# A change to a kernel

A Trainium2 kernel in Tile. Each change is traced through the code before it is run; then its result is given, and at the end why.

## The inputs

From the reference program:

~~~python
D_MODEL = 1024
BATCH = 1
SEQ = 1024
DEPTH = 1
N_MEM = 256
RWKV_HEAD = 64
RWKV_WIDTH = D_MODEL
RWKV_HEADS = RWKV_WIDTH // RWKV_HEAD
DECAY_LORA = 64
AAA_LORA = 64
VRES_LORA = 32
RWKV_GN_EPS = 64e-5
CONV_WIDTH = D_MODEL
CONV_KERNEL = 31
LN_EPS = 1e-5
MEM_HEADS = 4
MEM_WIDTH = D_MODEL
MEM_HEAD_DIM = MEM_WIDTH // MEM_HEADS
N_BRANCH = 3
RMS_EPS = 1e-6
SHIFT_SIZES = (RWKV_WIDTH, RWKV_WIDTH, RWKV_WIDTH, DECAY_LORA, AAA_LORA)
REST_SIZES = (RWKV_WIDTH, 2 * CONV_WIDTH, CONV_WIDTH, MEM_WIDTH, MEM_WIDTH, N_BRANCH * D_MODEL)
RWKV_SHIFT = sum(SHIFT_SIZES)
N_IN = RWKV_SHIFT + sum(REST_SIZES)
_first_inputs = first_inputs
_narrow_inputs = first_inputs
DEPTH_2 = 2
GLA_HEADS = 4
GLA_DK = 32
GLA_DV = 64
GLA_RANK = 16
GLA_GATE_TEMP = 16.0
DIFF_HEADS = 4
DIFF_HD = 64
DIFF_DV = 2 * DIFF_HD
HGRN_HEADS = 4
HGRN_DK = 64
HGRN_DV = 64
CHUNK = 16
Q_BLOCK = 128
ROPE_THETA = 10000.0
EPS = 1e-6
F_FLOOR = 1e-30
GLA_W = GLA_HEADS * GLA_DV
IN_W = sum(IN_SIZES)
def setup_inputs(seed=0):
    out = dict(first_inputs(seed))
    for name, value in second_inputs(seed + 1).items():
        if name != "x":
            out[name + "_2"] = value
    return out
def setup_inputs(seed=0):
    import zlib
    import numpy as np
    out = dict(_drawn_inputs(seed))
    spreads = {}
    factors = {'norm_pre_2': 2.986,
     'norm_post_2': 6.221,
     'gla_wa2_fwd_2': 7.369,
     'gla_ba_fwd_2': 8.0,
     'gla_wa2_bwd_2': 7.09,
     'gla_ba_bwd_2': 8.0,
     'gla_norm_2': 8.0,
     'diff_lq1_2': 8.0,
     'diff_lk1_2': 8.0,
     'diff_lq2_2': 6.663,
     'diff_lk2_2': 8.0,
     'diff_norm_2': 8.0,
     'hgrn_lb_logits_2': 7.618,
     'hgrn_norm_2': 8.0}
    for name, (base, spread) in spreads.items():
        noise = np.random.default_rng([zlib.crc32(name.encode()), seed]).standard_normal(out[name].shape)
        drawn = base * np.exp(spread * noise) if base else spread * noise
        out[name] = __import__('jax').numpy.asarray(drawn.astype(out[name].dtype))
    for name, factor in factors.items():
        out[name] = (out[name] * factor).astype(out[name].dtype)
    return out
~~~

## The kernel

This version passes the check below. Parts that the changes do not touch are left out, as marked.

~~~python
import math
from collections import deque
from contextlib import ExitStack, nullcontext
import numpy as np
import concourse.bass as bass
import concourse.tile as tile
from concourse import mybir
F32 = mybir.dt.float32
R32 = mybir.dt.float32r
BF16 = mybir.dt.bfloat16
U8 = mybir.dt.uint8
AF = mybir.ActivationFunctionType
ALU = mybir.AluOpType
# ... lines 14 to 28 stand in the diff
         ("b_proj_conv", 8), ("g_mem_norm", 8), ("g_final", 8), ("norm_pre_2", 16), ("norm_post_2", 16)]
VOFF, _o = {}, 0
for _n, _w in _VECS:
    VOFF[_n] = _o
# ... lines 33 to 38 left out
def _consts():
    C = {}
    p = np.arange(128)
# ... lines 42 to 55 left out
    C["rst"] = np.tile((t != 0) * 1.0, (128, 8))
    for h in (1, 2, 4, 8, 16, 32):
        C[f"blk{h}"] = ((s[:, None] // (2 * h) == t[None, :] // (2 * h)) & (s[:, None] // h != t[None, :] // h)) * 1.0
    C["eps"] = np.tile(np.array([1e-6, 64e-5, 1e-5, 8 * math.log(2.0), 0, 0, 0, 0]), (128, 1))
# ... lines 60 to 66 left out
NCONST = _o
def _rope():
# ... lines 69 to 71 left out
    p = np.arange(128) % 64
    fr = p % 16 + 16 * (p // 32)
    sg = np.where(p % 32 < 16, -1.0, 1.0)
    return np.ascontiguousarray(np.stack([np.cos(ang)[fr], sg[:, None] * np.sin(ang)[fr]], 1).astype(np.float32))
def pack(inp):
    f = np.ascontiguousarray
    A = {}
    A["consts"] = f(np.concatenate([a for a in _C.values()], axis=1).astype(np.float32))
    A["xT"] = f(inp["x"][0].T.reshape(8, 128, 1024).transpose(1, 0, 2))
    A["memT"] = f(inp["mem"][0].T.reshape(8, 128, 256).transpose(1, 0, 2))
    def ctiles(w):
        n = w.shape[1] // 128
        return f(w.reshape(8, 128, n, 128).transpose(2, 1, 0, 3))
# ... lines 85 to 91 stand in the diff
    cols.append(inp["w_dw"][0].reshape(31, 8, 128).transpose(2, 1, 0).reshape(128, 248))
    gh = (np.array([0, 2, 1, 3])[:, None] * 32 + np.arange(32)[None, :]).reshape(-1)
    cols.append(inp["gla_ba_fwd_2"][:, gh].T)
    cols.append(inp["gla_ba_bwd_2"][:, gh].T)
    cols.append(np.concatenate([inp["gla_norm_2"]] * 2, axis=1).T)
    cols.append(inp["diff_norm_2"].T)
    cols.append(np.concatenate([inp["hgrn_norm_2"]] * 2, axis=1).T)
    cols.append(inp["hgrn_lb_logits_2"].reshape(4, 128).T)
    cols.append(np.concatenate([inp["diff_lq1_2"], inp["diff_lq2_2"]], axis=1).T)
    cols.append(np.concatenate([inp["diff_lk1_2"], inp["diff_lk2_2"]], axis=1).T)
    A["vecs"] = f(np.concatenate(cols, axis=1))
    w2 = inp["w_in_2"]
    rp = np.concatenate([np.arange(0, 16), np.arange(32, 48), np.arange(16, 32), np.arange(48, 64)])
# ... lines 105 to 120 left out
class Stream:
    def __init__(self, tc, items):
        self.tc, self.q, self.g = tc, deque(items), None
    def burst(self, n=1):
        while n and (self.g or self.q):
            if self.g is None:
                self.g = self.q.popleft()()
            if self.g is None or next(self.g, True):
                self.g = None
            else:
                n -= 1
    def feed(self, n, late=0):
        with self.tc.high_priority(offset=-late):
            while n > 0 and (self.g or self.q):
                if self.g is None:
                    self.g = self.q.popleft()()
                for _ in self.g or ():
                    pass
                self.g = None
                n -= 1
    def reach(self, left):
        while len(self.q) > left or (len(self.q) == left and self.g):
            self.burst()
# ... lines 144 to 150 stand in the diff
    def C(self, n):
        o, w = COFF[n]
        return self.const[:, o:o + w]
    def V(self, n, j=0):
        o = VOFF[n] + j
        return self.vecs[:, o:o + 1]
    def act(self, out, in_, func=AF.Copy, **kw):
        with self.tc.issue_after(self.one_table) if self.one_table and func in (AF.Ln, AF.Exp) else nullcontext():
            self.nc.scalar.activation(out=out, in_=in_, func=func, **kw)
    def tt(self, out, a, b, op, eng=None):
        (eng or self.nc.vector).tensor_tensor(out=out, in0=a, in1=b, op=op)
    def mul(self, out, a, b, eng=None):
        self.tt(out, a, b, ALU.mult, eng)
    def stt(self, out, a, s, b, op0, op1):
        self.nc.vector.scalar_tensor_tensor(out=out, in0=a, scalar=s, in1=b, op0=op0, op1=op1)
    def ts(self, out, a, s1, s2, op0=ALU.mult, op1=ALU.add, eng=None):
        (eng or self.nc.vector).tensor_scalar(out=out, in0=a, scalar1=s1, scalar2=s2, op0=op0, op1=op1)
    def lo(self, out, src, hi, eng=None):
        self.tt(out, src, hi.bitcast(F32), ALU.subtract, eng)
    def put(self, o, sl, src, eng=None):
        self.act(o[0][:, sl], src)
        self.lo(o[1][:, sl], src, o[0][:, sl], eng)
    def wtile(self, src, ks=range(8), keep=None):
# ... lines 174 to 185 left out
    def mm3(self, ps, w, act, sl, ks=range(8), ends=None):
        first, last = (0, 7) if ends is None else ends
        for k in ks:
            (hi, lo), (ah, al) = w[k], act[k]
            for i, (l, r) in enumerate(((hi, ah), (hi, al), (lo, ah))):
                self.mm(ps, l, r[:, sl], k == first and i == 0, k == last and i == 2)
# ... lines 192 to 194 left out
    def mm(self, out, lhsT, rhs, start=True, stop=True):
        self.pin(self.nc.tensor.matmul(out, lhsT=lhsT, rhs=rhs, start=start, stop=stop))
    def tr(self, out, in_):
        self.pin(self.nc.tensor.transpose(out, in_, self.C("ident")))
    def mm2(self, out, lhsT, rhs, start=True, stop=True):
        for h in HEADS:
            self.mm(out[h], lhsT[h], rhs[h], start, stop)
    def build(self, upto=("rwkv", "comb", "layer0", "out0", "layer1", "out1")):
        nc, tc = self.nc, self.tc
        with ExitStack() as es:
            self.cp = es.enter_context(self.tpool(name="cp", bufs=1))
            self.wp = es.enter_context(self.tpool(name="wp", bufs=3))
            self.dr = es.enter_context(self.tpool(name="dr", bufs=1, space=DRAM))
            self.const = self.cp.tile([128, NCONST], F32, name="const")
            nc.sync.dma_start(out=self.const, in_=self.A["consts"])
            self.vecs = self.cp.tile([128, NVEC], F32, name="vecs")
            nc.sync.dma_start(out=self.vecs, in_=self.A["vecs"])
            for n in ("d_rwkv", "d_x", "d_y"):
                setattr(self, n, self.dr.tile([8, 128, 1024], F32, name=n))
            self.stg = es.enter_context(self.tpool(name="st", bufs=3))
            self.omu = self.derived("mu_shift", 0, 25, -1.0, 1.0)
            self.hw0 = self.derived("w0", 0, 16, 0.5, 0.0)
# ... lines 217 to 224 stand in the diff
                if "rwkv" in upto:
                    self.rwkv()
                if "comb" in upto:
                    self.combine()
# ... lines 229 to 233 left out
    def start(self, main):
        nc = self.nc
        with (self.tpool(name="nx", bufs=1) as p, self.tpool(name="nxp", bufs=1, space=PSUM) as pp,
              self.tpool(name="nxm", bufs=1, side="right") as pr, self.tpool(name="nxq", bufs=2, space=PSUM) as pm):
# ... lines 238 to 241 left out
            for k in range(8):
# ... lines 243 to 245 left out
                sq = p.tile([128, 1024], F32, tag="sq", bufs=2, name="sq")
                self.act(sq, x, AF.Square)
                for h, sl in self.halves():
                    self.mm(ss[h], self.C("ones"), sq[:, sl], k == 0, k == 7)
            rs = p.tile([128, 1024], F32, name="rs")
            for h, sl in self.halves():
                self.act(rs[:, sl], ss[h], AF.Ln, bias=self.eps(0), scale=1.0 / 1024)
            self.act(rs, rs, AF.Exp, scale=-0.5)
            self.one_table = None
            for h, sl in self.halves():
                for k in range(8):
                    t = xs[k][:, sl]
                    self.stt(t, t, self.V("g_norm", k), rs[:, sl], ALU.mult, ALU.mult)
# ... lines 259 to 268 stand in the diff
        return t
    def eps(self, i):
        o, _ = COFF["eps"]
        return self.const[:, o + i:o + i + 1]
    def spill(self, name):
# ... lines 274 to 287 stand in the diff
                self.nc.sync.dma_start(out=dst[:, sl], in_=t)
            yield
    def staged(self):
        return self.stg.tile([128, 512], F32, tag="st", name="st")
    def p_shift(self, j, dst=None, out=None):
        mu, om = self.V("mu_shift", j), self.omu[:, j:j + 1]
        last = self.stg.tile([128, 1], F32, tag="last", name="last", bufs=2)
        def evac(h, sl, ps):
            t = self.staged() if out is None else out[:, sl]
            self.act(t, ps, scale=om)
            self.stt(t[:, 1:512], ps[:, 0:511], mu, t[:, 1:512], ALU.mult, ALU.add)
# ... lines 299 to 304 left out
    def p_silu(self, w, dst):
        def evac(h, sl, ps):
            t = self.staged()
            self.act(t, ps, AF.Tanh, scale=0.5)
            self.stt(t, t, 1.0, ps, ALU.add, ALU.mult)
            return t
        return self.project(w, evac, dst)
    def p_silu_le(self, w, dst, halves=(0, 1)):
        def evac(h, sl, ps):
# ... lines 314 to 316 left out
            self.act(t, t, AF.Ln, bias=self.C("ones")[:, 0:1])
            self.stt(t, ps, 0.0, t, ALU.min, ALU.subtract)
            self.act(t, t, AF.Exp)
# ... lines 320 to 331 stand in the diff
        def evac(h, sl, ps):
            x, sw = self.staged(), self.staged()
            self.act(x, ps, scale=scale)
            self.nc.vector.stream_shuffle(out=sw, in_=x, mask=[(i + 16) % 32 for i in range(32)])
            self.mul(sw, sw, self.rot[1][:, sl], eng=self.nc.gpsimd)
            self.mul(x, x, self.rot[0][:, sl], eng=self.nc.gpsimd)
            self.tt(x, x, sw, ALU.add)
            return x
        return self.project(w, evac, dst)
    def p_glu(self, i, dst):
        ts = []
        def gate(h, sl, ps):
            t = self.staged()
            self.act(t, ps, AF.Tanh, scale=0.5, bias=self.hbg[:, i:i + 1])
            self.ts(t, t, 0.5, 0.5)
            ts.append(t)
        def evac(h, sl, ps):
            self.stt(ts[h], ps, self.V("b_glu", i), ts[h], ALU.add, ALU.mult)
# ... lines 350 to 429 stand in the diff
        src = self.D[f"u{i}"]
        if h == 0:
            nc.gpsimd.memset(u[:, 0:30], 0.0)
            nc.sync.dma_start(out=u[:, 30:542], in_=src[:, 0:512])
            self.spill(f"uc{i}")
        else:
            nc.sync.dma_start(out=u, in_=src[:, 482:1024])
        acc = p1.tile([128, 512], F32, tag="uacc", name="uacc")
        self.act(acc, u[:, 0:512], AF.Identity, scale=self.V("w_dw", 31 * i), bias=self.V("b_dw", i))
        acg = p1.tile([128, 512], F32, tag="uacg", name="acg")
        for j in range(31 - GT, 31):
            t = acg if j == 31 - GT else p1.tile([128, 512], F32, tag="ut", name="ut")
            self.ts(t, u[:, j:j + 512], self.V("w_dw", 31 * i + j), None, ALU.mult, ALU.bypass, eng=nc.gpsimd)
            if t is not acg:
# ... lines 444 to 449 stand in the diff
        yield lambda: self.p_shift(24, self.spill("lora"))
        for pr in range(8):
# ... lines 452 to 481 stand in the diff
        c = f32("c")
        nc.vector.tensor_tensor_scan(out=c, data0=self.C("rst"), data1=sg, initial=0.0, op0=ALU.mult, op1=ALU.add)
        E1 = p1.tile([128, 8, 65], F32, tag="E1", name="E1")
        ecm = p2.tile([128, 8], F32, tag="ecm", name="ecm")
        c3 = ch(c)
# ... lines 487 to 492 stand in the diff
        ei = d
        self.act(ei, d, AF.Exp, scale=KAP)
# ... lines 495 to 580 stand in the diff
                self.mm2(xps[:, 256 + i * 64:256 + i * 64 + 64], bk[:, 1, i], Vst[:, n])
                self.mm2(yvp[:, i * 64:i * 64 + 64], Vst[:, n], MM[:, i, 1])
# ... lines 583 to 596 stand in the diff
        nc.vector.tensor_copy(out=T16, in_=self.C("i16").rearrange("p (o c) -> p o c", o=1).to_broadcast([128, 8, 16]))
        for s in range(15):
            w = 15 - s
            B = p2.tile([128, 8, 16], F32, tag="B", name="B")
            nc.vector.stream_shuffle(out=B[:, :, 0:w], in_=N16[:, :, s + 1:16], mask=[s] * 16 + [16 + s] * 16)
# ... lines 602 to 640 stand in the diff
            S = S1
        for n in range(8):
            q, i = divmod(n, 4)
            AR, X, gKV = U["AR"][q][:, i], U["X"][q][:, i], U["KV"][q][:, i]
            if n % 2 == 0:
                c2 = self.chp.tile([128, 2, 256], F32, tag="ch", name="ch")
# ... lines 647 to 672 stand in the diff
    def unit_post(self, U):
        pr, sl, bv, ys = U["pr"], U["sl"], U["bv"], U["ys"]
        f32 = lambda tag, pool: pool.tile([128, 512], F32, tag=tag, name=tag)
        sq = f32("xc", self.rp)
# ... lines 677 to 682 stand in the diff
        self.act(ys, ys, AF.Identity, scale=self.V("gn_g", pr), bias=self.V("gn_b", pr))
        self.tt(bv, bv, ys, ALU.add)
        g = f32("xc", self.rp)
        self.nc.sync.dma_start(out=g, in_=self.D[f"g{pr}"][:, sl])
        self.stt(bv, bv, 0.5, g, ALU.mult, ALU.mult)
        if pr == 7:
            self.put(self.hT[pr], sl, bv)
        else:
            self.nc.sync.dma_start(out=self.d_rwkv[pr, :, sl], in_=bv)
    def halves(self):
        return [(h, slice(h * 512, h * 512 + 512)) for h in range(2)]
    def split_in(self, src, o, sl):
# ... lines 695 to 706 left out
        for h, sl in self.halves():
# ... lines 708 to 731 left out
        for _ in self.branch_tile(*args):
            pass
    def combine(self):
        nc, tc = self.nc, self.tc
        with ExitStack() as es:
            ob = es.enter_context(self.tpool(name="ob", bufs=1, side="right"))
            self.fl = es.enter_context(self.tpool(name="bfl", bufs=2, space=PSUM))
            OB = [(ob.tile([128, 1024], R32, name=f"oh{j}"), ob.tile([128, 1024], R32, name=f"ol{j}")) for j in range(8)]
            with self.tpool(name="b2", bufs=2) as p2:
# ... lines 741 to 746 left out
                fill = Stream(tc, [lambda j=j: self.branch_tile(p2, 1, j, OB, self.A["w_proj_conv"], None) for j in range(8)])
# ... lines 748 to 757 left out
    def mem_norm(self, pr, p, pp):
# ... lines 759 to 763 left out
        sq = p.tile([128, 8, 256], F32, name="msq")
# ... lines 765 to 769 left out
        self.act(rs, rs, AF.Exp, scale=-0.5)
# ... lines 771 to 775 left out
    def mem_kv(self, i, mT, pp):
        j, v = divmod(i, 2)
        hd, e = divmod(j, 2)
        for n, shape in (f"mk{j}", [128, 256]), (f"mv{hd}", [128, 2, 256]):
            if n not in self.D:
                self.D[n] = self.dr.tile(shape, F32, name=n)
        w = self.wtile(self.A["w_mem_kv"][8 * v + j])
        ps = pp.tile([128, 512], F32, tag="mp", name="ps")
# ... lines 784 to 788 left out
        if v:
            tp = pp.tile([128, 512], F32, tag="mt", name="tp")
# ... lines 791 to 799 left out
    def mem(self, pool, O, burst, start):
        nc = self.nc
        p1, p2 = pool("m1", 1), pool("m2", 2)
        mmp, scp, ptp = pool("mmm", 2, space=PSUM), pool("msc", 2, space=PSUM), pool("mpt", 2, space=PSUM)
# ... lines 804 to 846 left out
        def split(pt):
            PT = []
# ... lines 849 to 854 left out
        def values(hd, sl, vm, PT):
            for e in range(2):
                t = self.staged()
                nc.sync.dma_start(out=t, in_=self.D[f"mg{2 * hd + e}"][:, sl])
                ap = mmp.tile([128, 512], F32, tag="mm", name="ap")
                es_ = slice(e * 128, e * 128 + 128)
                n = 0
                for m in range(2):
                    for l, r in ((0, 0), (0, 1), (1, 0)):
                        self.mm(ap, vm[:, l, m, es_], PT[m][r], n == 0, n == 5)
                        n += 1
                self.stt(t, ap, 0.5, t, ALU.mult, ALU.mult)
                self.put(O[2 * hd + e], sl, t)
        turns, outs = deque(), deque()
        self.pinned = True
        for i in range(32 + 3):
            if i < 32:
                hd, h, tt = i // 8, i // 4 % 2, i % 4
# ... lines 873 to 890 left out
        self.pinned = False
    def conv_ln(self, cl, sp):
# ... lines 893 to 895 left out
        for h, sl in self.halves():
            U, acc = [], f32("acc")
# ... lines 898 to 908 left out
            for j in range(8):
                self.tt(U[j], U[j], mean, ALU.subtract)
                sq = acc if j == 0 else f32("sq", bufs=2)
# ... lines 912 to 930 left out
    def boundary(self, p2, sp, wout, Y, T, l, wk=None):
# ... lines 932 to 937 left out
        for t0, t1 in ((0, 512), (512, 1024)) if l != 1 else CUT:
# ... lines 939 to 941 left out
            for j in range(8):
# ... lines 943 to 960 left out
                for i in range(2 if l is None else 1):
                    sq = acc[i] if j == 0 else tile_("sq")
# ... lines 963 to 965 left out
            def rstd(a, name, scale=None):
# ... lines 967 to 969 left out
                src = st
                if scale is not None:
                    self.mul(r, st, scale)
                    self.mul(r, r, scale)
                    src = r
# ... lines 975 to 984 left out
            else:
                a = tile_("acc1", bufs=1) if l == 0 else None
                for j in range(8):
# ... lines 988 to 993 left out
                    if l == 0:
                        sq = a if j == 0 else tile_("sq")
# ... lines 996 to 1013 left out
    def layer_stream(self, l):
        W = self.A["w_in_2"][l]
        P = lambda j, n, **kw: lambda **hs: self.p_func(W[j], self.spill(f"{n}_{l}"), **kw, **hs)
        S = lambda j, n: lambda **hs: self.p_silu_le(W[j], self.spill(f"{n}_{l}"), **hs)
# ... lines 1018 to 1027 left out
        for hd in range(4):
            for n, j, sc in (("q", DQ, 0.125), ("k", DK, 1.0)):
                yield lambda j=j + hd, n=f"d{hd}{n}_{l}", sc=sc: self.p_rope(W[j], self.spill(n), sc)
            yield P(DV + hd, f"d{hd}v")
    def load(self, pool, name, sl=slice(0, 1024), tag=None):
        t = pool.tile([128, sl.stop - sl.start], F32, tag=tag or name, name="ld")
        self.nc.sync.dma_start(out=t, in_=self.D[name][:, sl])
        return t
# ... lines 1036 to 1056 left out
        self.act(r, st, AF.Ln, scale=inv, bias=self.eps(0))
        self.act(r, r, AF.Exp, scale=-0.5)
# ... lines 1059 to 1065 left out
        self.one_table = ld.ins
# ... lines 1067 to 1088 left out
        for h, sl in self.halves():
            x = self.diff_load(f"{hd}v", l, sl)
            tp = psum.tile([128, 512], F32, tag=tag, name="tp")
# ... lines 1092 to 1146 left out
                D = p2.tile([128, 4, 8], F32, tag="D", name="D")
# ... lines 1148 to 1182 left out
    def p_ga(self, l, halves=(0, 1)):
# ... lines 1184 to 1188 left out
        r3 = raw[:, 0:256].rearrange("p (k c) -> p k c", k=8)
# ... lines 1190 to 1193 left out
        dst = [self.spill(f"s0z{d}_{l}") for d in range(2)]
# ... lines 1195 to 1226 left out
            def burst():
                if next(count) % SKIP:
                    stream.burst()
# ... lines 1230 to 1262 left out
        rows = [self.dr.tile([128, 512], F32, name=f"sv{n}_{l}") for n in range(8)]
        self.D[f"sv_{l}"] = rows
        def tile(n):
            ts_ = slice(n * 128, n * 128 + 128)
            ps = self.fl.tile([128, 512], F32, tag="fl", name="ps")
            for k in range(8):
                (hi, lo), (ah, al) = w[k], self.hT[k]
                for i, (a, b) in enumerate(((ah, hi), (al, hi), (ah, lo))):
                    self.mm(ps, a[:, ts_], b, k == 0 and i == 0, k == 7 and i == 2)
                if k == 3:
                    yield
            t = self.staged()
            self.act(t, ps)
            nc.sync.dma_start(out=rows[n], in_=t)
            yield
# ... lines 1278 to 1281 left out
        self.act(e, e, AF.Exp, scale=-1.0)
        self.act(e, e, AF.Ln, bias=self.C("ones")[:, 0:1])
        return e
    def scan_prep(self, i, l, lb):
# ... lines 1286 to 1292 left out
        I = dict(i=i, G=G, cells=[(slice(64 * e + g * dk, 64 * e + g * dk + dk), e, g) for g in range(G) for e in range(2)])
# ... lines 1294 to 1311 left out
        I.update(q=ld("q", 4), k=k, g=g)
# ... lines 1313 to 1335 left out
    def scan_levels(self, I, burst):
        nc = self.nc
        p1, p2 = self.s1, self.s2
        G, cells, q, (kf, kb), (gf, gb) = I["G"], I["cells"], I["q"], I["k"], I["g"]
        T = lambda tag, pool: pool.tile([128, 1024], F32, tag=tag, name=tag)
        AT = [T(f"AT{g}", p1) for g in range(G)]
# ... lines 1342 to 1386 left out
        I.update(AT=AT, tots=tots)
    def scan_out(self, I, l, nw, burst):
        nc = self.nc
        p1, p2 = self.s1, self.s2
# ... lines 1391 to 1463 left out
    arrays, aps = {}, {}
    for name, a in packed.items():
        arrays[f"in_{name}_dram"] = a
        aps[name] = nc.dram_tensor(f"in_{name}_dram", a.shape, mybir.dt.from_np(a.dtype), kind="ExternalInput").ap()
# ... lines 1468 to 1473 left out
~~~

## The check

Each version is built for the chip and then run in the instruction-level simulator with its race detector on. The run must end, and the outputs must be finite and agree with the reference within bounds. A version can fail by a data race, a semaphore race, a deadlock, NaN or inf, wrong values, a read of memory that it has not written, or a refusal by the build. The simulator fills memory that was never written with NaN and refuses most reads of bytes that still belong to an earlier tile. Tile gives a tile its slot at its first write; tiles of one tag take their slots in the order in which the code first writes them, while other ready work may be reordered; a deadlock over slots is found when the kernel is built. The race detector takes semaphore waits and drains, with what follows from them, as order. Queue order serves between TensorE's matmuls and transposes, except in the row-tile case below; on another engine it does not order a compute instruction's write after an earlier compute instruction's read, whatever the distance. It also counts as data races, when nothing orders them, two engines on one PSUM bank and 32-partition quadrant, reads included; two matmuls from different row tiles of one tiling mode into one bank and quadrant; and two Pool instructions in which different Q7 cores both read or both write the same 16 partitions, the cores being counted from each operand's start partition. A wait on an engine's compute instruction covers its earlier compute instructions. Most reads of SBUF or PSUM bytes last written under another tensor's name are refused, padding included.

## Change 1, to the kernel above

~~~diff
--- before.py
+++ after.py
@@ -14,15 +14,17 @@
 AX = mybir.AxisListType
 PSUM = bass.MemoryType.PSUM
 DRAM = bass.MemoryType.DRAM
-LATE = 100
 PREP = 200
-KV, MB, TAIL, U0, HB = 4, 2, 5, 13, 1
+KV, MB = 4, 2
+STEPS, LEAD, LEAD_IN = 24, 9, 72
 FIRST, SKIP, PV = 6, 14, 5
 RL, CUT = 2, ((0, 512), (512, 768), (768, 1024))
 GT = 11
 NEED = 10
 LAST = (0, 1, 6, 7, 2, 3, 4, 5)
 HEADS = (slice(0, 64), slice(64, 128))
+GRAM = (1, 0, 0, 1, 1, 1, 1, 1, 1, 1, 1, 1, 1, 1, 1, 1, 1, 0, 1, 0, 1, 0, 1, 0)
+PREP_AT = (9, 11, 13, 15, 17, 19)
 KAP = math.exp(-0.5)
 _VECS = [("g_norm", 8), ("mu_shift", 25), ("w0", 8), ("a0", 8), ("k_k", 8), ("k_a", 8), ("r_k", 8),
          ("gn_g", 8), ("gn_b", 8), ("b_glu", 16), ("b_dw", 8), ("ln_g", 8), ("ln_b", 8),
@@ -85,7 +87,10 @@
     A["w_in"] = ctiles(inp["w_in"][0])
     for n in ("w_proj_rwkv", "w_proj_conv", "w_proj_mem", "w_out", "w_mem_kv"):
         A[n] = ctiles(inp[n][0])
-    A["w_up"] = f(np.concatenate([inp["w_decay_up"][0], inp["w_aaa_up"][0]], axis=0))
+    up = np.zeros((128, 8, 2, 128), np.float32)
+    up[0:64, :, 0] = inp["w_decay_up"][0].reshape(64, 8, 128)
+    up[64:128, :, 1] = inp["w_aaa_up"][0].reshape(64, 8, 128)
+    A["w_up"] = f(up.reshape(128, 2048))
     cols = []
     for n, w in _VECS:
         cols.append(inp[n].reshape(w, 128).T)
@@ -144,7 +149,7 @@
 class Kern:
     def __init__(self, tc, A, out):
         self.tc, self.nc, self.A, self.out = tc, tc.nc, A, out
-        self.pinned, self.one_table, self.wlo_g = False, None, False
+        self.pinned, self.one_table, self.wlo_g, self.step = False, None, False, 4
         self.D = {}
     def tpool(self, **kw):
         return self.tc.tile_pool(reuse_waits="tile", **kw)
@@ -217,8 +222,6 @@
             self.oka = self.derived("k_a", 0, 8, -1.0, 1.0)
             self.hbg = self.derived("b_glu", 8, 8, 0.5, 0.0)
             self.hln = self.derived("ln_g", 0, 16, 0.5, 0.0)
-            self.z16 = self.cp.tile([1, 128], BF16, name="z16")
-            nc.vector.memset(self.z16, 0.0)
             with self.tpool(name="hp", bufs=1) as hp:
                 self.hT = [(hp.tile([128, 1024], R32, name=f"hh{k}"), hp.tile([128, 1024], R32, name=f"hl{k}"))
                            for k in range(8)]
@@ -259,10 +262,12 @@
                     self.put(self.hT[k], sl, t, nc.vector if h else nc.gpsimd)
             kv = Stream(self.tc, [lambda j=j: self.mem_kv(j, mT, pm) for j in range(16)])
             kv.feed(KV)
+            n = 0
             while kv.q:
                 main.feed(1)
                 kv.feed(2)
-            main.feed(17 - (17 - KV) // 2)
+                n += 1
+            main.feed(LEAD - n)
     def derived(self, name, j, n, a, b):
         t, o = self.cp.tile([128, n], F32, name="c_" + name), VOFF[name] + j
         self.ts(t, self.vecs[:, o:o + n], a, b)
@@ -274,14 +279,14 @@
         if name not in self.D:
             self.D[name] = self.dr.tile([128, 1024], F32, name=name)
         return self.D[name]
-    def project(self, wsrc, evac, dst=None, halves=(0, 1), step=4):
+    def project(self, wsrc, evac, dst=None, halves=(0, 1)):
         w = self.wtile(wsrc)
         for h in halves:
             sl = slice(h * 512, h * 512 + 512)
             ps = self.fl.tile([128, 512], F32, tag="fl", name="ps")
-            for k in range(0, 8, step):
-                self.mm3(ps, w, self.hT, sl, range(k, k + step))
-                if k + step < 8:
+            for k in range(0, 8, self.step):
+                self.mm3(ps, w, self.hT, sl, range(k, k + self.step))
+                if k + self.step < 8:
                     yield
             t = evac(h, sl, ps)
             if dst is not None:
@@ -320,12 +325,12 @@
             self.mul(t, t, ps)
             return t
         return self.project(w, evac, dst, halves)
-    def p_func(self, w, dst, func=AF.Copy, halves=(0, 1), step=4, **kw):
+    def p_func(self, w, dst, func=AF.Copy, halves=(0, 1), **kw):
         def evac(h, sl, ps):
             t = self.staged()
             self.act(t, ps, func, **kw)
             return t
-        return self.project(w, evac, dst, halves, step)
+        return self.project(w, evac, dst, halves)
     def p_rope(self, w, dst, scale):
         if self.rot is None:
             self.rot = self.rope(self.s1, ("Vst1", "AT1"))
@@ -350,80 +355,107 @@
             return ts[h]
         yield from self.project(self.A["w_in"][41 + i], gate)
         yield from self.project(self.A["w_in"][33 + i], evac, dst)
+        self.tap_q += [self.taps(i, h) for h in range(2)]
     def rwkv(self):
         nc, tc = self.nc, self.tc
         with ExitStack() as es, ExitStack() as es1:
             pool = lambda n, b, **kw: es.enter_context(self.tpool(name=n, bufs=b, **kw))
             self.fl = pool("fl", 2, space=PSUM)
-            main, fill = Stream(tc, self.rwkv_stream()), Stream(tc, self.rwkv_fillers())
-            FILL = len(fill.q)
-            self.start(main)
+            dense, bursts = self.rwkv_dense()
+            self.start(dense)
             p1 = self.r1 = es1.enter_context(self.tpool(name="r1", bufs=1, side="right"))
             p2, p3, p4 = self.r2, self.r3, self.r4 = pool("r2", 2), pool("r3", 3), pool("r4", 4)
             self.rp = pool("rp", 1)
             self.mmp, self.tp, self.gp, self.chp, self.yp = (
                 pool("mmp", 1, space=PSUM), pool("tp", 2, space=PSUM), pool("gp", 1, space=PSUM),
                 pool("chp", 1, space=PSUM), pool("yp", 1, space=PSUM))
-            self.L2 = [p1.tile([128, 4, 64], F32, name=f"l2{i}") for i in range(2)]
-            for t in self.L2:
-                nc.gpsimd.memset(t, 0.0)
-            self.wlo_g = True
-            units = [self.unit_prep(0)]
-            self.unit_gram(units[0])
-            units.append(self.unit_prep(1))
-            for u in range(16):
-                self.pinned = u >= U0
-                self.unit_chain(units[u], None if u % 2 == 0 else units[u - 1]["S"], (lambda: fill.burst(HB)) if u >= U0 else lambda: None)
-                self.pinned = False
-                if u == 14:
-                    self.unit_out(units[14])
-                    self.unit_gram(units[15])
-                    continue
-                if u < 15:
-                    self.unit_gram(units[u + 1])
-                if u < 14:
-                    units.append(self.unit_prep(u + 2))
-                self.unit_out(units[u])
-                if u < 14:
-                    self.unit_post(units[u])
-                    main.feed(2)
-                    fill.feed(len(fill.q) - TAIL - (FILL - TAIL) * (13 - u) // 14)
-            while len(fill.q) > 2 or fill.g:
-                fill.burst()
+            self.L2 = p1.tile([128, 8, 64], F32, name="l2")
+            nc.gpsimd.memset(self.L2, 0.0)
+            self.wlo_g, self.step = True, 2
+            self.pinned = True
+            units = [dict(pr=u // 2, sl=slice(u % 2 * 512, u % 2 * 512 + 512)) for u in range(16)]
+            self.tap_q, taken = deque(), 0
+            for _ in self.lead_in(units):
+                dense.burst(2)
+                taken += 2
+            left = bursts - taken
+            for u, U in enumerate(units):
+                chain = self.unit_chain(U, None if u % 2 == 0 else units[u - 1]["S"])
+                gram = self.unit_gram(units[u + 1]) if u < 15 else iter(())
+                prep = self.unit_prep(units[u + 2]) if u < 14 else iter(())
+                late = self.unit_prep_end(units[u + 1]) if 1 <= u < 15 else iter(())
+                post = self.unit_post(units[u - 1]) if 1 <= u < 15 else iter(())
+                for s in range(STEPS):
+                    next(chain, None)
+                    if GRAM[s]:
+                        for _ in range(GRAM[s]):
+                            next(gram, None)
+                    if s < 3:
+                        next(late, None)
+                    if s in (1, 3):
+                        next(post, None)
+                    if s in PREP_AT:
+                        next(prep, None)
+                    self.next_tap()
+                    done = left * (u * STEPS + s) // (16 * STEPS)
+                    dense.burst(left * (u * STEPS + s + 1) // (16 * STEPS) - done)
+                for g in (chain, gram, prep):
+                    for _ in g:
+                        pass
+                self.unit_out(U)
+            while self.tap_q:
+                self.next_tap()
+            self.pinned = False
+            while len(dense.q) > 2 or dense.g:
+                dense.burst()
             for h in range(2):
-                for f in fill.q:
+                for f in dense.q:
                     for _ in f(halves=(h,)):
                         pass
-                self.unit_post(units[14 + h])
+                for _ in self.unit_post(units[14 + h]):
+                    pass
                 sl = slice(h * 512, h * 512 + 512)
                 for j in range(7):
                     r = p2.tile([128, 512], F32, tag="krv"[j % 3], name="ri")
                     nc.sync.dma_start(out=r, in_=self.d_rwkv[j, :, sl])
                     self.put(self.hT[j], sl, r)
-            self.wlo_g = False
+            self.wlo_g, self.step = False, 4
             es1.close()
             with self.tpool(name="cl", bufs=1, side="right") as cl:
                 self.conv_ln(cl, self.tp)
+    def rwkv_dense(self):
+        q, n = [], 0
+        main, fill = list(self.rwkv_stream()), deque(self.rwkv_fillers())
+        q += main[:LEAD]
+        main = main[LEAD:]
+        bursts = 8 * (97 - LEAD - 2)
+        for u in range(-1, 16):
+            new = main[2 * u:2 * u + 2] if 0 <= u < 12 else []
+            q += new
+            n += 8 * len(new)
+            while fill and n < LEAD_IN + (bursts - LEAD_IN) * (u + 1) // 16:
+                k, f = fill.popleft()
+                q.append(f)
+                n += 8 * k
+        q += [f for _, f in fill]
+        return Stream(self.tc, q), bursts
     def rwkv_fillers(self):
         for i in range(8):
-            yield lambda i=i: self.p_glu(i, self.spill(f"u{i}"))
-            if i:
-                for h in range(2):
-                    yield lambda i=i, h=h: self.taps(i - 1, h)
+            yield 2, lambda i=i: self.p_glu(i, self.spill(f"u{i}"))
             if i < 4:
                 for j in (2 * i, 2 * i + 1):
-                    yield lambda j=j: self.p_func(self.A["w_in"][57 + j], self.spill(f"q{j}"), scale=1.0 / 16)
+                    yield 1, lambda j=j: self.p_func(self.A["w_in"][57 + j], self.spill(f"q{j}"), scale=1.0 / 16)
             else:
                 for j in (2 * i - 8, 2 * i - 7):
-                    yield lambda j=j: self.p_silu(self.A["w_in"][65 + j], self.spill(f"mg{j}"))
-        for h in range(2):
-            yield lambda h=h: self.taps(7, h)
+                    yield 1, lambda j=j: self.p_silu(self.A["w_in"][65 + j], self.spill(f"mg{j}"))
         for j in range(8):
-            yield lambda j=j: self.p_silu(self.A["w_in"][49 + j], self.spill(f"cg{j}"))
+            yield 1, lambda j=j: self.p_silu(self.A["w_in"][49 + j], self.spill(f"cg{j}"))
         for b in range(3):
             for j in range(8):
-                yield lambda j=8 * b + j, **hs: self.p_func(self.A["w_in"][73 + j], self.spill(f"y{j}"), AF.Tanh, step=1,
-                                                            scale=0.5, **hs)
+                yield 1, lambda j=8 * b + j, **hs: self.p_func(self.A["w_in"][73 + j], self.spill(f"y{j}"), AF.Tanh, scale=0.5, **hs)
+    def next_tap(self):
+        while self.tap_q and next(self.tap_q[0], True):
+            self.tap_q.popleft()
     def taps(self, i, h):
         nc, p1 = self.nc, self.r1
         u = p1.tile([128, 542], F32, tag="uh", name="uh")
@@ -444,6 +476,7 @@
                 self.tt(acg, acg, t, ALU.add, eng=nc.gpsimd)
         for j in range(1, 31 - GT):
             self.stt(acc, u[:, j:j + 512], self.V("w_dw", 31 * i + j), acc, ALU.mult, ALU.add)
+            yield False
         self.tt(acc, acc, acg, ALU.add)
         nc.sync.dma_start(out=self.D[f"uc{i}"][:, h * 512:h * 512 + 512], in_=acc)
     def rwkv_stream(self):
@@ -452,30 +485,41 @@
             for n, j in (("k", 8), ("r", 0), ("v", 16)):
                 yield lambda n=n, j=j, pr=pr: self.p_shift(j + pr, self.spill(f"{n}{pr}"))
             yield lambda pr=pr: self.p_silu(self.A["w_in"][25 + pr], self.spill(f"g{pr}"))
-    def unit_prep(self, u):
+    def lead_in(self, units):
+        yield from self.unit_prep(units[0])
+        yield from self.unit_prep_end(units[0])
+        prep = self.unit_prep(units[1])
+        for n, _ in enumerate(self.unit_gram(units[0])):
+            if n > 6:
+                next(prep, None)
+            yield
+        for _ in prep:
+            yield
+        yield from self.unit_prep_end(units[1])
+    def unit_prep(self, U):
         nc = self.nc
-        pr, hf = divmod(u, 2)
-        sl = slice(hf * 512, hf * 512 + 512)
+        pr, sl = U["pr"], U["sl"]
         p1, p2, p4, mmp, tp = self.r1, self.r2, self.r4, self.mmp, self.tp
         f32 = lambda tag, pool=p1: pool.tile([128, 512], F32, tag=tag, name=tag)
         ch = lambda t: t.rearrange("p (n c) -> p n c", c=64)
-        U = dict(pr=pr, sl=sl)
         def load(tag, src, pool=p2):
             t = f32(tag, pool)
             nc.sync.dma_start(out=t, in_=src[:, sl])
             return t
         k, r, v = (load(n, self.D[f"{n}{pr}"]) for n in ("k", "r", "v"))
-        lx = load("lx", self.D["lora"], p1)
+        lx = load("sq", self.D["lora"], p1)
         self.act(lx[0:64], lx[0:64], AF.Tanh)
-        wup = p2.tile([128, 128], F32, tag="wup", name="wup")
-        nc.sync.dma_start(out=wup, in_=self.A["w_up"][:, pr * 128:pr * 128 + 128])
+        wup = p2.tile([128, 256], F32, tag="wup", name="wup")
+        nc.sync.dma_start(out=wup, in_=self.A["w_up"][:, pr * 256:pr * 256 + 256])
         zps = mmp.tile([128, 512], F32, tag="mm", name="zps")
-        self.mm(zps, wup[0:64], lx[0:64])
+        self.mm(zps, wup[:, 0:128], lx)
+        yield
         sg = f32("sg")
         self.act(sg, zps, AF.Tanh, bias=self.hw0[:, pr:pr + 1], scale=0.5)
         self.ts(sg, sg, 0.5, 0.5)
         aps = mmp.tile([128, 512], F32, tag="mm", name="aps")
-        self.mm(aps, wup[64:128], lx[64:128])
+        self.mm(aps, wup[:, 128:256], lx)
+        yield
         av = f32("av")
         self.act(av, aps, AF.Tanh, bias=self.hw0[:, 8 + pr:9 + pr], scale=0.5)
         self.ts(av, av, 0.5, 0.5)
@@ -487,6 +531,7 @@
         cm = c3[:, :, 31:32]
         d = sg
         self.tt(ch(d), c3, cm.to_broadcast([128, 8, 64]), ALU.subtract)
+        yield
         self.act(E1[:, :, 1:65], ch(d), AF.Exp, scale=-KAP)
         self.act(E1[:, :, 0:1], cm, AF.Exp, scale=KAP)
         self.act(ecm.rearrange("p (n o) -> p n o", o=1), cm, AF.Exp, scale=-KAP)
@@ -495,86 +540,98 @@
         gN = p2.tile([128, 8], F32, tag="gN", name="gN")
         self.mul(gN[:, 0:7], E1[:, 0:7, 64], ecm[:, 1:8])
         nc.vector.tensor_copy(out=gN[:, 7:8], in_=E1[:, 7, 64:65])
+        yield
         sq = f32("sq")
         self.act(sq, k, AF.Square, scale=self.V("k_k", pr))
         nps = mmp.tile([128, 512], F32, tag="mm", name="nps")
         self.mm(nps, self.C("bones"), sq)
+        yield
         ri = sq
         self.ts(ri, nps, 1e-24, None, op0=ALU.max, op1=ALU.bypass)
         self.act(ri, ri, AF.Ln, scale=2.0 ** 16)
         self.act(ri, ri, AF.Exp, scale=-0.5, bias=self.eps(3))
         kkn = f32("kkn")
         self.stt(kkn, k, self.V("k_k", pr), ri, ALU.mult, ALU.mult)
+        U.update(k=k, r=r, v=v, E1=E1, kkn=kkn, av=av, c=c, gN=gN, ecm=ecm, ei=ei)
+        yield
+    def unit_prep_end(self, U):
+        pr, k, r, v, E1, kkn, av = (U[n] for n in ("pr", "k", "r", "v", "E1", "kkn", "av"))
+        ch = lambda t: t.rearrange("p (n c) -> p n c", c=64)
         ARs = []
         for q in range(2):
             qs = slice(4 * q, 4 * q + 4)
-            AR = p4.tile([128, 4, 128], F32, tag="AR", name="AR")
+            AR = self.r4.tile([128, 4, 128], F32, tag="AR", name="AR")
             self.stt(AR[:, :, 0:64], ch(kkn)[:, qs], -1.0, E1[:, qs, 0:64], ALU.mult, ALU.mult)
             self.mul(AR[:, :, 64:128], ch(r)[:, qs], E1[:, qs, 1:65])
             ARs.append(AR)
+        U.update(AR=ARs)
         bt = kkn
         self.mul(bt, kkn, av)
         kp = av
         self.act(kp, av, AF.Identity, scale=self.V("k_a", pr), bias=self.oka[:, pr:pr + 1])
         self.mul(kp, kp, k)
-        pb = c
+        U.update(bt=bt, kp=kp)
+        yield
+        pb = U["c"]
         self.stt(pb, r, self.V("r_k", pr), kp, ALU.mult, ALU.mult)
-        bps = mmp.tile([128, 512], F32, tag="mm", name="bps")
+        bps = self.mmp.tile([128, 512], F32, tag="mm", name="bps")
         self.mm(bps, self.C("bones"), pb)
-        bv = f32("bv", self.r3)
+        yield
+        bv = self.r3.tile([128, 512], F32, tag="bv", name="bv")
         self.mul(bv, bps, v)
-        U.update(AR=ARs, gN=gN, ecm=ecm, bv=bv, ei=ei, bt=bt, kp=kp, v=v)
-        return U
+        U.update(bv=bv)
+        yield
     def unit_gram(self, U):
         nc = self.nc
         p1, p2, p4, tp = self.r1, self.r2, self.r4, self.tp
-        ARs, gN, ei, bt, kp, v = (U[n] for n in ("AR", "gN", "ei", "bt", "kp", "v"))
+        v = U["v"]
         f32 = lambda tag, pool=p1: pool.tile([128, 512], F32, tag=tag, name=tag)
         ch = lambda t: t.rearrange("p (n c) -> p n c", c=64)
         q4 = lambda tag, pool, w=64: pool.tile([128, 4, w], F32, tag=tag, name=tag)
-        ident = self.C("ident")
+        psum = lambda: tp.tile([128, 512], F32, tag="t", name="tps")
         NM = p1.tile([128, 8, 2, 64], F32, tag="NM", name="NM")
         mask = lambda n: self.C(n).rearrange("p (o u c) -> p o u c", o=1, u=1).to_broadcast([128, 2, 2, 64])
         YV = f32("YV", p2)
-        for n in ("X", "KV", "bT", "M", "TT"):
+        for n in ("X", "KV", "bT", "M"):
             U[n] = []
-        vps = tp.tile([128, 512], F32, tag="t", name="vps")
+        vps = psum()
         for n in range(8):
             for h in HEADS:
                 self.mm(vps[h, n * 64:n * 64 + 64], v[h, n * 64:n * 64 + 64], self.C("bctr")[h, h])
         Vst = p1.tile([128, 8, 64], F32, tag="Vst", name="Vst")
         self.act(Vst.rearrange("p n c -> p (n c)"), vps)
-        for q in range(2):
-            qs = slice(4 * q, 4 * q + 4)
-            AR = ARs[q]
-            BK = p2.tile([128, 2, 4, 64], F32, tag="BK", name="BK")
-            for x, src in enumerate((bt, kp)):
-                self.mul(BK[:, x], ch(src)[:, qs], ch(ei)[:, qs])
-            MM = p4.tile([128, 4, 2, 64], F32, tag="M", name="MM")
-            for i in range(0, 4, 2):
-                n = 4 * q + i
-                g = self.gp.tile([128, 2, 4, 64], F32, tag="g", name="g")
-                for e in range(2):
-                    for x in range(2):
-                        self.mm2(g[:, e, 2 * x:2 * x + 2], BK[:, x, i + e], AR[:, i + e])
-                self.mul(NM[:, n:n + 2], g[:, :, 0::2], mask("strict"))
-                self.mul(MM[:, i:i + 2], g[:, :, 1::2], mask("incl"))
+        yield
+        BKs, MMs, bks = [], [], []
+        def grams(q, i):
+            AR, n = U["AR"][q], 4 * q + i
+            if i == 0:
+                BK = p2.tile([128, 2, 4, 64], F32, tag="BK", name="BK")
+                for x, src in enumerate((U["bt"], U["kp"])):
+                    self.mul(BK[:, x], ch(src)[:, 4 * q:4 * q + 4], ch(U["ei"])[:, 4 * q:4 * q + 4])
+                BKs.append(BK)
+                MMs.append(p4.tile([128, 4, 2, 64], F32, tag="M", name="MM"))
+            BK, MM = BKs[q], MMs[q]
+            g = self.gp.tile([128, 2, 4, 64], F32, tag="g", name="g")
+            for e in range(2):
+                for x in range(2):
+                    self.mm2(g[:, e, 2 * x:2 * x + 2], BK[:, x, i + e], AR[:, i + e])
+            self.mul(NM[:, n:n + 2], g[:, :, 0::2], mask("strict"))
+            self.mul(MM[:, i:i + 2], g[:, :, 1::2], mask("incl"))
+        def turned(q):
             bk = p4.tile([128, 2, 4, 64], F32, tag="bT", name="bk")
-            tps = tp.tile([128, 512], F32, tag="t", name="tps")
+            tps = psum()
             for x in range(2):
                 for i in range(2):
                     c0 = x * 256 + i * 128
-                    self.tr(tps[:, c0:c0 + 128], BK[:, x, 2 * i:2 * i + 2].rearrange("p n c -> p (n c)"))
+                    self.tr(tps[:, c0:c0 + 128], BKs[q][:, x, 2 * i:2 * i + 2].rearrange("p n c -> p (n c)"))
             t5 = tps.rearrange("p (x n h c) -> p x n h c", x=2, n=2, h=2)
             for i, rows in enumerate(HEADS):
                 for e, h in enumerate(HEADS):
-                    o, src = bk[h, :, i::2], t5[rows, :, :, e]
-                    if i == e or True:
-                        self.act(o, src)
-                    else:
-                        nc.vector.tensor_copy(out=o, in_=src)
-            xps = tp.tile([128, 512], F32, tag="t", name="xps")
-            yvp = tp.tile([128, 512], F32, tag="t", name="yvp")
+                    self.act(bk[h, :, i::2], t5[rows, :, :, e])
+            bks.append(bk)
+        def values(q):
+            bk, MM = bks[q], MMs[q]
+            xps, yvp = psum(), psum()
             for i in range(4):
                 n = 4 * q + i
                 self.mm2(xps[:, i * 64:i * 64 + 64], NM[:, n, 1], Vst[:, n])
@@ -583,14 +640,29 @@
             X, gKV = q4("X", p4), q4("gKV", p4)
             x4 = xps.rearrange("p (x n c) -> p x n c", x=2, c=64)
             self.act(X, x4[:, 0])
-            self.mul(gKV, x4[:, 1], gN[:, qs].rearrange("p (n o) -> p n o", o=1).to_broadcast([128, 4, 64]))
+            self.mul(gKV, x4[:, 1], U["gN"][:, 4 * q:4 * q + 4].rearrange("p (n o) -> p n o", o=1).to_broadcast([128, 4, 64]))
             self.act(YV[:, q * 256:q * 256 + 256], yvp[:, 0:256])
             for n, t in (("X", X), ("KV", gKV), ("bT", bk[:, 0]), ("M", MM[:, :, 0])):
                 U[n].append(t)
+        grams(0, 0)
+        yield
+        grams(0, 2)
+        yield
+        turned(0)
+        yield
+        grams(1, 0)
+        yield
+        values(0)
+        grams(1, 2)
+        yield
+        turned(1)
+        yield
+        values(1)
+        yield
         Nst = NM[:, :, 0]
         n16 = f32("n16")
-        m16 = self.C("m16").rearrange("p (o c) -> p o c", o=1).to_broadcast([128, 8, 64])
-        self.mul(ch(n16), Nst, m16)
+        wide = lambda n: self.C(n).rearrange("p (o c) -> p o c", o=1).to_broadcast([128, 8, 64])
+        self.mul(ch(n16), Nst, wide("m16"))
         N16 = p1.tile([128, 8, 16], F32, tag="N16", name="N16")
         nc.vector.tensor_reduce(out=N16, in_=n16.rearrange("p (n b t) -> p n t b", b=4, t=16), axis=AX.X, op=ALU.add)
         T16 = p1.tile([128, 8, 16], F32, tag="T16", name="T16")
@@ -602,39 +674,40 @@
             tm = p1.tile([128, 8, 16], F32, tag="tm", name="tm")
             self.mul(tm[:, :, 0:w], B[:, :, 0:w], T16[:, :, s:s + 1].to_broadcast([128, 8, w]))
             self.tt(T16[:, :, s + 1:16], T16[:, :, s + 1:16], tm[:, :, 0:w], ALU.add)
+            if s % 3 == 2 and s < 14:
+                yield
         Tst = n16
         self.mul(Tst.rearrange("p (n b t) -> p n b t", b=4, t=16),
                  T16.rearrange("p n (o t) -> p n o t", o=1).to_broadcast([128, 8, 4, 16]),
                  self.C("m16").rearrange("p (o b t) -> p o b t", o=1, b=4).to_broadcast([128, 8, 4, 16]))
-        for q in range(2):
-            qs = slice(4 * q, 4 * q + 4)
-            T4 = ch(Tst)[:, qs]
-            L1, L2 = q4("L1", p2), self.L2[q]
-            nl = q4("nl", p1)
-            self.mul(nl, Nst[:, qs], self.C("ml1").rearrange("p (o c) -> p o c", o=1).to_broadcast([128, 4, 64]))
-            nc.vector.transpose(out=L1, in_=nl)
-            for b in (0, 64):
-                nc.vector.transpose(out=L2[b + 32:b + 64, :, 0:32], in_=Nst[b:b + 32, qs, 32:64])
-            y = q4("yst", p1)
-            for lv in range(2):
-                Tb = q4("Tb", p2)
-                nc.vector.transpose(out=Tb, in_=T4)
-                yp_ = tp.tile([128, 512], F32, tag="t", name="yps1")
-                for i in range(4):
-                    self.mm2(yp_[:, i * 64:i * 64 + 64], (L1, L2)[lv][:, i], T4[:, i])
-                self.act(y.rearrange("p n c -> p (n c)"), yp_[:, 0:256])
-                for i in range(4):
-                    self.mm2(yp_[:, 256 + i * 64:256 + i * 64 + 64], Tb[:, i], y[:, i])
-                d4 = yp_[:, 256:512].rearrange("p (n c) -> p n c", c=64)
-                TT = q4("TT", p4) if lv else T4
-                self.tt(TT, T4, d4, ALU.add)
-            U["TT"].append(TT)
-        U["YV"] = YV
-    def unit_chain(self, U, S, burst):
+        yield
+        T8 = ch(Tst)
+        t8 = lambda tag, pool=p1: pool.tile([128, 8, 64], F32, tag=tag, name=tag)
+        L1, nl = t8("L1"), t8("yst")
+        self.mul(nl, Nst, wide("ml1"))
+        nc.vector.transpose(out=L1, in_=nl)
+        for b in (0, 64):
+            nc.vector.transpose(out=self.L2[b + 32:b + 64, :, 0:32], in_=Nst[b:b + 32, :, 32:64])
+        for lv in range(2):
+            Tb = t8("Tb")
+            nc.vector.transpose(out=Tb, in_=T8)
+            yps = psum()
+            for n in range(8):
+                self.mm2(yps[:, n * 64:n * 64 + 64], (L1, self.L2)[lv][:, n], T8[:, n])
+            y = t8("yst")
+            self.act(y.rearrange("p n c -> p (n c)"), yps)
+            yield
+            dps = psum()
+            for n in range(8):
+                self.mm2(dps[:, n * 64:n * 64 + 64], Tb[:, n], y[:, n])
+            TT = t8("TT", p2) if lv else T8
+            self.tt(TT, T8, ch(dps), ALU.add)
+            yield
+        U["TT"], U["YV"] = TT, YV
+    def unit_chain(self, U, S):
         p2, p3 = self.r2, self.r3
         gN = U["gN"]
-        yps = self.yp.tile([128, 512], F32, tag="y", name="yps")
-        self.mm(yps, self.z16, self.const[0:1, 0:256].bitcast(BF16), True, False)
+        yps = U["y"] = self.yp.tile([128, 512], F32, tag="y", name="yps")
         if S is not None:
             S1 = p3.tile([128, 64], F32, tag="S", name="S1")
             self.act(S1, S, scale=U["ecm"][:, 0:1])
@@ -647,26 +720,25 @@
             c1 = c2[:, n % 2]
             ysl = yps[:, n * 64:n * 64 + 64]
             Z = X
-            if S is not None:
+            first = S is None
+            if not first:
                 self.mm2(c1[:, 0:64], AR[:, 0:64], S)
                 Z = p2.tile([128, 64], F32, tag="Z", name="Z")
                 self.tt(Z, c1[:, 0:64], X, ALU.add)
                 gS = p2.tile([128, 64], F32, tag="gS", name="gS")
                 self.stt(gS, S, gN[:, n:n + 1], gKV, ALU.mult, ALU.add)
-                burst()
-            self.mm2(c1[:, 64:128], U["TT"][q][:, i], Z)
+                self.mm2(ysl, S, AR[:, 64:128], True, False)
+                yield
+            self.mm2(c1[:, 64:128], U["TT"][:, n], Z)
             SA = p2.tile([128, 64], F32, tag="SA", name="SA")
             self.act(SA, c1[:, 64:128])
-            burst()
+            yield
             self.mm2(c1[:, 128:192], U["bT"][q][:, i], SA)
             Sn = p3.tile([128, 64], F32, tag="S", name="S")
-            self.stt(Sn, c1[:, 128:192], gN[:, n:n + 1], gKV if S is None else gS, ALU.mult, ALU.add)
-            if S is not None:
-                self.mm2(ysl, S, AR[:, 64:128], False, False)
-            self.mm2(ysl, SA, U["M"][q][:, i], False, n == 7)
-            burst()
-            S = Sn
-        U["S"], U["y"] = S, yps
+            self.stt(Sn, c1[:, 128:192], gN[:, n:n + 1], gKV if first else gS, ALU.mult, ALU.add)
+            self.mm2(ysl, SA, U["M"][q][:, i], first, True)
+            S = U["S"] = Sn
+            yield
     def unit_out(self, U):
         U["ys"] = self.rp.tile([128, 512], F32, tag="ys", name="ys", bufs=2)
         self.tt(U["ys"], U["y"], U["YV"], ALU.add)
@@ -677,6 +749,7 @@
         self.act(sq, ys, AF.Square)
         vps = self.mmp.tile([128, 512], F32, tag="mm", name="vps2")
         self.mm(vps, self.C("bones"), sq)
+        yield
         self.act(sq, vps, AF.Ln, scale=1.0 / 64, bias=self.eps(1))
         self.act(sq, sq, AF.Exp, scale=-0.5)
         self.mul(ys, ys, sq)
~~~

### Trace

1. Hunks in order.
- Constants: LATE, TAIL, U0 and HB go; STEPS, LEAD, LEAD_IN, GRAM and PREP_AT arrive.
- `pack`: w_up becomes [128, 2048], zero-padded.
- `Kern`: `self.step`; `z16` removed.
- `start`: feeds LEAD items.
- `project`/`p_func`: step taken from `self.step`.
- `p_glu`: queues taps.
- `rwkv`: generators stepped 24 times per unit, pinned; `L2` is one tile.
- `rwkv_dense`, fillers, `next_tap`, `taps`: new order and yields.
- `unit_prep` split with `unit_prep_end`; lx uses tag "sq"; wup is 256 wide.
- `unit_gram`: segments; TT is [128,8,64].
- `unit_chain`: y accumulation without the zeroing matmul.
- `unit_post`: one yield.

2. w_up. `up[0:64, :, 0]` and `up[64:128, :, 1]` flatten to column pr*256 + x*128. `wup[:, 0:128]` is decay rows with zeros below, and `wup[:, 128:256]` the reverse. lx rows 0:64 are tanh and rows 64:128 raw, all finite, so the zero rows add nothing. K=128 replaces two 64-row tiles. The values agree.

3. PSUM bits of the y bank. Before, a K=1 matmul with start=True covered columns 0:512 and everything later accumulated. Now, for n=3, `self.mm2(ysl, S, AR[:, 64:128], True, False)` clears the bank's bits in the head's quadrants and overwrites columns 192:256. Then `self.mm2(ysl, SA, ..., first, True)` with first False adds. Does another first_mm in that bank fall between? The matmuls in between go to ch, t, g, mm and fl banks. The next start in y is n=4, after n=3 is closed. The Trainium skill (PSUM) says first_mm clears bits and not data, so columns 0:192 survive. At n=0 of an even unit `first` is True and the SA matmul overwrites alone. Each head keeps its own row tile and its own two quadrants. This place is sound.

4. Are generator products ready? Prep segments end in six yields, and PREP_AT has six entries; the `U.update(k=..., ei=ei)` comes before the sixth. prep_end has three yields, and s<3 gives three calls, the last setting bv. Gram yields: 1 for Vst, 7 for grams/turned/values, 4 in the s loop (2, 5, 8, 11), 1, then 4, so 17. GRAM has 1+14+3 = 18 ones, so the final assignment of `U["TT"]` runs at s=22, before chain u+1 exists. At u=1: gram(2) at s=0 needs only v; AR, bt and kp come from late at s=0, and grams(0,0) runs at s=3. At u=0 unit 1 was completed by `lead_in`. At u=14 late covers unit 15. Chain yields 23 or 24 times.

5. Single slots, iteration u, with prep(u+2) at s=9..19. `sg` is rewritten at s=11; ei of u+1 is last read in grams(1,0) at s=6. `av` at s=13 follows kp's last read at s=6; `c` at s=13 follows pb at s=1; E1 at s=15 follows its reads at s=0; kkn at s=19 follows s=6. lx in "sq" is read by zps (s=9) and aps (s=11), and sq is first written at s=17. In `lead_in`, prep(1) starts at n=7, while ei(0) is last read at n=4. None of these inverts.

6. Does tag "mm", bufs 1, invert? At s=1 late writes bps, then post writes its mm tile, and `self.mul(bv, bps, v)` is emitted only at s=2. The post matmul must wait for that mul. The mul needs bps (earlier on PE), v, and a bv slot. bv has three slots: u-1 and u are live and u-2 was released by post in the previous iteration. The mul therefore hangs on nothing behind the waiting matmul, even with PE pinned, and Vector work may be reordered ahead. No cycle.

7. gN, bufs 2: gN(u+2) is first written at s=15 while `self.stt(Sn, ..., gN[:, n:n + 1]...)` of chain u reads gN(u) until s=23. Can that wait close a loop? The readers of gN(u+2) are values and chain code of later iterations. nps, ri and kkn at s=17/19 do not read gN. E1 and ecm are only held longer, and their next writes come an iteration later. So chain u finishes, gN(u) frees, and the mul follows. ecm(u) is last read when chain u opens at the latest, so it frees early.

8. Other rings. AR, M, bT, X and gKV have four slots, two per unit, for units u and u+1. TT, YV and BK have two. YV(u-1) is freed by unit_out(u-1). ys, bufs 2: at the end units 14 and 15 are held, with 12 and 13 posted. "S" has three slots with two live. "t" has two: values takes both, and yps is drained by the act. Within gram, nl in "yst" is read into L1 before y is written; y and Tb of level 0 are read by dps before level 1 writes them.

9. L2. `nc.gpsimd.memset(self.L2, 0.0)` fills [128,8,64] under this name; the transposes write rows 32:64 and 96:128, columns 0:32, as 32x32 blocks from Nst. The remainder reads zero. L1 is written in full.

10. DRAM availability. `start`: KV=4 leaves 12 kv items, six rounds, n=6, then feed(3): nine items, which are lora and pairs 0 and 1. lead_in yields 6+3+17+0+3 = 29, so taken=58 and left=630. The total in projections, each `p_glu` counted as two, is 33+64 = 97, bursts 8*86 = 688. The queue: fillers reach n=80; k2, r2 reach 96; fillers 112; v2 ends at 120. Unit 4's prep is at u=2, s=9, after about 58+630*57/384 = 151 bursts. In general v of pair p ends by about 77p-19 at most, and bursts done are about 78.7p-6. The stores precede the loads in code for every pair.

11. Taps. p_glu's end, after both halves are stored, appends two taps; `tap_q` exists before lead_in and r1 is open. Each yields False 19 times, so 304 calls out of 384, plus the drain loop before `es1.close()`. h=0 makes `uc{i}` before h=1 uses it. uacc, uh and ut are used by one tap at a time.

12. Tail. Could the burst loop overrun the last two items? When g ends inside `burst`, the next item is popped, so the loop may drain everything and `for f in dense.q` is empty. The outputs y are then still all written and hT is overwritten only later, so values are unaffected. `self.step` changes only with no project part-way: feed completes its items, and the tail drains.

13. Space. PSUM is 2+1+2+1+1+1 = 8 banks. SBUF: lx -2 KiB, nl -1, yst +1, wup +1; L1, Tb, TT and L2 are even. The total falls. Any hidden users of z16, LATE or a `step` keyword would be in left-out lines, and no printed line has one.

14. Weighing. The riskiest new accesses are the y accumulation, closed by start=True on the S matmul ahead of each SA matmul, or on the SA matmul itself at n=0 of an even unit, and the gN and mm slot waits, closed by their freeing readers depending on nothing later. The forecast is that the build finds no cycle and the results match.

Verdict before the run: it passes the check (chance of passing: 83 in 100).

### Result

The version passed the check. It also gave the right result on a Trainium2 chip.

## Why change 1 passed

A near version produced NaN or inf:

~~~text
NonfiniteError: v7_14440 has 65536 nan elements, 100%
~~~

From that version to this one:

~~~diff
--- before.py
+++ after.py
@@ -17,5 +17,5 @@
 PREP = 200
 KV, MB = 4, 2
-STEPS, LEAD = 24, 9
+STEPS, LEAD, LEAD_IN = 24, 9, 72
 FIRST, SKIP, PV = 6, 14, 5
 RL, CUT = 2, ((0, 512), (512, 768), (768, 1024))
@@ -426,26 +426,32 @@
     def rwkv_dense(self):
         q, n = [], 0
-        main, fill = list(self.rwkv_stream()), list(self.rwkv_fillers())
+        main, fill = list(self.rwkv_stream()), deque(self.rwkv_fillers())
         q += main[:LEAD]
         main = main[LEAD:]
-        for u in range(16):
-            q += main[2 * u:2 * u + 2]
-            q += fill[len(fill) * u // 16:len(fill) * (u + 1) // 16]
-        q += main[32:]
-        return Stream(self.tc, q), 8 * (97 - LEAD - 2)
+        bursts = 8 * (97 - LEAD - 2)
+        for u in range(-1, 16):
+            new = main[2 * u:2 * u + 2] if 0 <= u < 12 else []
+            q += new
+            n += 8 * len(new)
+            while fill and n < LEAD_IN + (bursts - LEAD_IN) * (u + 1) // 16:
+                k, f = fill.popleft()
+                q.append(f)
+                n += 8 * k
+        q += [f for _, f in fill]
+        return Stream(self.tc, q), bursts
     def rwkv_fillers(self):
         for i in range(8):
-            yield lambda i=i: self.p_glu(i, self.spill(f"u{i}"))
+            yield 2, lambda i=i: self.p_glu(i, self.spill(f"u{i}"))
             if i < 4:
                 for j in (2 * i, 2 * i + 1):
-                    yield lambda j=j: self.p_func(self.A["w_in"][57 + j], self.spill(f"q{j}"), scale=1.0 / 16)
+                    yield 1, lambda j=j: self.p_func(self.A["w_in"][57 + j], self.spill(f"q{j}"), scale=1.0 / 16)
             else:
                 for j in (2 * i - 8, 2 * i - 7):
-                    yield lambda j=j: self.p_silu(self.A["w_in"][65 + j], self.spill(f"mg{j}"))
+                    yield 1, lambda j=j: self.p_silu(self.A["w_in"][65 + j], self.spill(f"mg{j}"))
         for j in range(8):
-            yield lambda j=j: self.p_silu(self.A["w_in"][49 + j], self.spill(f"cg{j}"))
+            yield 1, lambda j=j: self.p_silu(self.A["w_in"][49 + j], self.spill(f"cg{j}"))
         for b in range(3):
             for j in range(8):
-                yield lambda j=8 * b + j, **hs: self.p_func(self.A["w_in"][73 + j], self.spill(f"y{j}"), AF.Tanh, scale=0.5, **hs)
+                yield 1, lambda j=8 * b + j, **hs: self.p_func(self.A["w_in"][73 + j], self.spill(f"y{j}"), AF.Tanh, scale=0.5, **hs)
     def next_tap(self):
         while self.tap_q and next(self.tap_q[0], True):
~~~

The tightest place is `prep = self.unit_prep(units[u + 2])`, which loads `k`, `r` and `v` from DRAM tiles that the dense stream stores only as bursts are spent. Rule, from the code: the store must be issued before the load, because Tile orders a read only after writes already traced. `rwkv_dense` now counts 8 bursts per projection and 16 per `p_glu`, and meters the fillers between the `main` items by `n < LEAD_IN + ...`.

For pair 7, 496 bursts precede `v7` and its first half is stored at burst 500. The load comes at u=12, s=9, after 58 + 630·297//384 = 545.

The near version split `fill` by item count, so a `p_glu` counted as one item. Before `v7` stood 22 `main` items and 38 fillers, eight of them `p_glu`: 8·(22+46) = 544 bursts. At 545 the `v7` item had only begun; its first half would be stored at 548. The DRAM tile existed, but its left half was unwritten. The message fits exactly: `v7` with 65536 NaNs, which is 128·512, the half that unit 14 loads. By the same count pair 6 was still in time: 460 needed, 466 done.

The trace in hindsight. The forecast was right. Step 10 decided it. Its bound "77p-19 at most" against "78.7p-6" bursts done recounts correctly for every pair, and for pair 7 the exact figures are 504 against 545. The pass also settles steps 3, 6 and 7: the y bank without the zeroing matmul, and the waits on the `mm` and `gN` slots. Step 13 left the left-out lines unread for uses of `z16` and `LATE`; the pass shows that no executed line has one.

To carry over. When producers are advanced in metered bursts and consumers load their DRAM results at fixed steps, weigh each queue item by the bursts it really takes and compare bursts needed with bursts done for every pair, the last one included.
